# A change to a kernel

A Trainium2 kernel in Tile. Each change is traced through the code before it is run; then its result is given, and at the end why.

## The inputs

From the reference program:

~~~python
D_MODEL = 1024
BATCH = 1
SEQ = 512
DEPTH = 2
GRID_W = 64
CTX_LEN = 256
QBLOCK = 128
ROPE_THETA = 10000.0
NORM_EPS = 1e-6
NEG_INF = -1e30
DIFF_HEADS = 4
DIFF_QK_DIM = 32
DIFF_V_DIM = 64
SWA_Q_HEADS = 4
SWA_KV_HEADS = 2
SWA_HEAD_DIM = 64
WINDOW = 128
MLA_HEADS = 4
MLA_Q_RANK = 192
MLA_KV_RANK = 128
MLA_NOPE_DIM = 64
MLA_ROPE_DIM = 32
MLA_V_DIM = 64
GQA_Q_HEADS = 4
GQA_KV_HEADS = 2
GQA_HEAD_DIM = 64
FFN_DIM = 2816
CONV_WIDTH = 3
N_MOD = 6
DIFF_COLS = 4 * DIFF_HEADS * DIFF_QK_DIM + DIFF_HEADS * DIFF_V_DIM
SWA_COLS = (SWA_Q_HEADS + 2 * SWA_KV_HEADS) * SWA_HEAD_DIM
MLA_COLS = MLA_Q_RANK + MLA_KV_RANK + MLA_ROPE_DIM
GQA_COLS = (GQA_Q_HEADS + 2 * GQA_KV_HEADS) * GQA_HEAD_DIM
IN_COLS = DIFF_COLS + SWA_COLS + MLA_COLS + GQA_COLS
MIX_WIDTH = (DIFF_HEADS * DIFF_V_DIM + SWA_Q_HEADS * SWA_HEAD_DIM
             + MLA_HEADS * MLA_V_DIM + GQA_Q_HEADS * GQA_HEAD_DIM)
kernel_name = "hybrid_head_group_diffusion_trunk"
def setup_inputs(seed: int = 0) -> dict:
    key = jax.random.key(seed)
    keys = iter(jax.random.split(key, 32))
    L, D = DEPTH, D_MODEL
    def normal(shape, scale):
        return jax.random.normal(next(keys), shape, jnp.float32) * scale
    def gain(shape):
        return 1.0 + normal(shape, 0.05)
    return {
        "x": normal((BATCH, SEQ, D), 1.0),
        "c": normal((BATCH, D), 1.0),
        "ctx": normal((BATCH, CTX_LEN, D), 1.0),
        "c_ctx": normal((D,), 1.0),
        "w_mod": normal((L, D, N_MOD * D), 0.5 * D ** -0.5),
        "b_mod": normal((L, N_MOD * D), 0.01),
        "g_mix_pre": gain((L, D)),
        "g_mix_post": gain((L, D)),
        "g_ffn_pre": gain((L, D)),
        "g_ffn_post": gain((L, D)),
        "w_in": normal((L, D, IN_COLS), D ** -0.5),
        "diff_lam_q1": normal((L, DIFF_QK_DIM), 0.1),
        "diff_lam_k1": normal((L, DIFF_QK_DIM), 0.1),
        "diff_lam_q2": normal((L, DIFF_QK_DIM), 0.1),
        "diff_lam_k2": normal((L, DIFF_QK_DIM), 0.1),
        "diff_g_sub": gain((L, DIFF_V_DIM)),
        "swa_sink": normal((L, SWA_Q_HEADS), 1.0),
        "mla_g_q": gain((L, MLA_Q_RANK)),
        "mla_g_kv": gain((L, MLA_KV_RANK)),
        "mla_w_uq": normal((L, MLA_Q_RANK, MLA_HEADS * (MLA_NOPE_DIM + MLA_ROPE_DIM)), MLA_Q_RANK ** -0.5),
        "mla_w_ukv": normal((L, MLA_KV_RANK, MLA_HEADS * (MLA_NOPE_DIM + MLA_V_DIM)), MLA_KV_RANK ** -0.5),
        "gqa_g_q": gain((L, GQA_HEAD_DIM)),
        "gqa_g_k": gain((L, GQA_HEAD_DIM)),
        "w_out": normal((L, MIX_WIDTH, D), MIX_WIDTH ** -0.5),
        "ffn_w_up": normal((L, D, 2 * FFN_DIM), D ** -0.5),
        "ffn_conv_w": normal((L, CONV_WIDTH, 2 * FFN_DIM), CONV_WIDTH ** -0.5),
        "ffn_conv_b": normal((L, 2 * FFN_DIM), 0.01),
        "ffn_w_down": normal((L, FFN_DIM, D), FFN_DIM ** -0.5),
    }
def setup_inputs(seed=0):
    import zlib
    import numpy as np
    out = dict(_drawn_inputs(seed))
    spreads = {}
    factors = {'g_mix_pre': 2.896,
     'g_ffn_post': 2.824,
     'diff_lam_k1': 3.392,
     'diff_lam_q2': 6.309,
     'diff_lam_k2': 8.0,
     'diff_g_sub': 13.042,
     'swa_sink': 64.0,
     'mla_g_q': 8.0,
     'mla_g_kv': 6.954,
     'gqa_g_q': 8.0,
     'gqa_g_k': 8.0,
     'ffn_conv_b': 8.0}
    for name, (base, spread) in spreads.items():
        noise = np.random.default_rng([zlib.crc32(name.encode()), seed]).standard_normal(out[name].shape)
        drawn = base * np.exp(spread * noise) if base else spread * noise
        out[name] = jnp.asarray(drawn.astype(out[name].dtype))
    for name, factor in factors.items():
        out[name] = (out[name] * factor).astype(out[name].dtype)
    return out
~~~

## The kernel

This version passes the check below. Parts that the changes do not touch are left out, as marked.

~~~python
import math
from contextlib import ExitStack
import numpy as np
import concourse.bacc as bacc
import concourse.bass as bass
import concourse.tile as tile
from concourse import mybir
from concourse.bass_utils import run_bass_kernel_spmd
F32 = mybir.dt.float32
F32R = mybir.dt.float32r
AF = mybir.ActivationFunctionType
ALU = mybir.AluOpType
AX = mybir.AxisListType
PSUM = bass.MemoryType.PSUM
DRAM = bass.MemoryType.DRAM
P = 128
D = 1024
KD = D // P
S = 512
C = 256
T = S + C
L = 2
FFN = 2816
NF = FFN // P
EPS = 1e-6
NEG = -1e30
def _rot_rows(nheads, dim, half):
    n = dim // 4
    return [(h, a, half, i) for h in range(nheads) for a in range(2) for i in range(n)]
def _rot_cols(base, heads, dim):
    n = dim // 4
    out = []
    for half in range(2):
        for h in heads:
            for a in range(2):
                for i in range(n):
                    out.append(base + h * dim + a * 2 * n + half * n + i)
    return out
# ... lines 39 to 58 left out
DQ0, DK0, DQ1, DK1, SQ0, SQ1, SK, GQ0, GQ1, GK, ML0, ML1, ML2 = range(13)
def _take(w, cols):
    cols = np.asarray(cols)
    out = np.zeros(w.shape[:-1] + (len(cols),), w.dtype)
    ok = cols >= 0
    out[..., ok] = w[..., cols[ok]]
    return out
def _ktiles(w):
    lead = w.shape[:-2]
    k = w.shape[-2] // P
    return np.moveaxis(w.reshape(lead + (k, P, w.shape[-1])), -3, -2)
def _col(v):
    lead = v.shape[:-1]
    return np.moveaxis(v.reshape(lead + (v.shape[-1] // P, P)), -1, 0).reshape(P, -1)
PC_LAYER = {}
_o = 0
for _n, _w in (("gmp", 8), ("gmo", 8), ("gfp", 8), ("gfo", 8), ("bm", 48), ("w0", 44), ("w1", 44), ("w2", 44),
               ("cb", 44), ("gsub", 1), ("gq", 1), ("gk", 1), ("mq", 2), ("mkv", 1), ("sink", 4)):
    PC_LAYER[_n] = (_o, _w)
    _o += _w
PC_N = _o
def _tables():
# ... lines 81 to 83 left out
    def make(dim):
        n = dim // 4
        inv = (np.float32(10000.0) ** (-np.arange(n, dtype=np.float32) / np.float32(n))).astype(np.float32)
        r = np.arange(64) % (2 * n)
        a, i = r // n, r % n
        ang = np.where(a[:, None] == 0, row[None], col[None]).astype(np.float32) * inv[i][:, None]
        c, s = np.cos(ang).astype(np.float32), np.sin(ang).astype(np.float32)
        return np.concatenate([c, c], 0), np.concatenate([s, -s], 0)
# ... lines 92 to 99 left out
    m[:, 4] = np.where(k <= q, 0.0, NEG)
    mask = np.ascontiguousarray(m[:, 1:6]).reshape(P, 5 * P)
    sel = np.zeros((P, 4), np.float32)
    r = np.arange(P)
    for h in range(2):
        sel[:, h] = (r % 64) // 32 == h
        sel[:, 2 + h] = r // 64 == h
    return rope, mask, sel
def host_arrays(inp):
    f = {k: np.asarray(v) for k, v in inp.items()}
    a = {}
    xt = np.concatenate([f["x"][0].T, f["ctx"][0].T], 1)
    a["xt"] = xt.reshape(KD, P, T).transpose(1, 0, 2)
    a["cv"] = np.broadcast_to(np.stack([f["c"][0], f["c_ctx"]])[None], (P, 2, D))
# ... lines 114 to 116 left out
    a["winv"] = np.stack([_ktiles(_take(wi, t)) for t in (vd, vs)], 1)
    a["xn"] = np.concatenate([f["x"][0], f["ctx"][0]], 0).reshape(T // P, P, D)
    a["ct"] = np.stack([f["c"][0], f["c_ctx"]], 1).reshape(KD, P, 2).transpose(1, 0, 2)
    wm = f["w_mod"][0][:, :2 * D].reshape(KD, P, 2, 4, 256).transpose(3, 1, 0, 2, 4)
# ... lines 121 to 123 left out
    qn = [h * 96 + d for h in range(4) for d in range(64)]
    uqc = _take(uq, qn + [c + 64 if True else 0 for c in _rot_cols_mla()])
    uqp = np.zeros((L, 256, 384), np.float32)
    uqp[:, :192] = uqc
# ... lines 128 to 134 left out
    def put(name, l, v):
        o, w = PC_LAYER[name]
        pc[l][:, o:o + w] = np.asarray(v).reshape(P, w)
    r = np.arange(P)
    d64 = (r % 32) // 16 * 32 + (r // 64) * 16 + (r % 16)
    for l in range(L):
# ... lines 141 to 155 left out
        put("mkv", l, f["mla_g_kv"][l])
        put("sink", l, np.broadcast_to(f["swa_sink"][l][None], (P, 4)))
    a["pc"] = pc
    lam = np.stack([f["diff_lam_q1"], f["diff_lam_k1"], f["diff_lam_q2"], f["diff_lam_k2"]], 1)
    a["lam"] = np.broadcast_to(lam[None], (P,) + lam.shape)
    a["rope"], a["mask"], a["sel"] = _tables()
    a["ident"] = np.eye(P, dtype=np.float32)
    return {k: np.ascontiguousarray(v) for k, v in a.items()}
def _rot_cols_mla():
    out = []
    for half in range(2):
        for h in range(4):
            for ax in range(2):
                for i in range(8):
                    out.append(h * 96 + ax * 16 + half * 8 + i)
    return out
I32 = mybir.dt.int32
PB, PP = (5, 5), (3, 3)
ORDER = ("DQ0 DK0 late +4 Vd DQ1 SK d0 mask DK1 +3 SQ0 d1 +1 GK Vs +6 GQ0 SQ1 d2 cs0 cs1 GQ1 cs2 cs3 d3 +4 mla cg0 cg1 "
         "cg2 +4 mla cg3 +2 mla cl0 cl1 cl2 cl3 s0 s1 ctx s2 s3 g0 g1 g2 g3 l0 l1 l2 l3 rest out",
         "DQ0 Vd DK0 DK1 GQ0 mask Vs DQ1 SQ1 d0 SK d1 d2 GK GQ1 SQ0 d3 s0 s1 s2 mla mla g0 g1 g2 s3 mla out g3 "
         "l0 l1 l2 l3")
class Hidden:
    def __init__(self, pool, x=True, c=True):
        if x:
            self.x = [pool.tile([P, KD, S], F32R, tag="hx", name="hx") for _ in range(2)]
        if c:
            self.c = [pool.tile([P, KD, C], F32R, tag="hc", name="hc") for _ in range(2)]
    def seg(self, part, k, o, n):
        return self.x[part][:, k, o:o + n] if o < S else self.c[part][:, k, o - S:o - S + n]
class Prog:
    def __init__(self, tc, I, out, dump=None):
        self.tc, self.nc, self.I, self.out = tc, tc.nc, I, out
        self.dump = dump or {}
        self.ps = {}
    def pcc(self, l, name, j=0, n=1):
        o, _ = PC_LAYER[name]
        return self.pc[l][:, o + j:o + j + n]
    def split(self, src, hi, lo, eng):
        self.nc.scalar.activation(out=hi, in_=src, func=AF.Copy)
        eng.tensor_tensor(out=lo, in0=src, in1=hi.bitcast(F32), op=ALU.subtract)
    def weights(self, src, cols, pool=None, tags=("wh", "wl"), bufs=2, eng=None, raw="wr"):
        nc = self.nc
        raw = (self.wp if raw == "wr" else pool).tile([P, 1024], F32, tag=raw, bufs=2, name="wr")
        self.gate = nc.sync.dma_start(out=raw[:, :cols], in_=src)
        hi = (pool or self.wp).tile([P, 1024], F32R, tag=tags[0], bufs=bufs, name="wh")
        lo = (pool or self.wp).tile([P, 1024], F32R, tag=tags[1], bufs=bufs, name="wl")
        self.split(raw[:, :cols], hi[:, :cols], lo[:, :cols], eng or nc.gpsimd)
        return hi, lo
    def mm3(self, ps, lh, ll, rh, rl, first, last):
        mm = self.nc.tensor.matmul
        mm(ps, lh, rh, start=first, stop=False)
        mm(ps, lh, rl, start=False, stop=False)
        mm(ps, ll, rh, start=False, stop=last)
    def bank(self, tag):
        p, n, tag = (self.ps[tag] + (tag,))[:3]
        return p.tile([P, 512], F32, tag=tag, bufs=n, name=tag)
    def psum(self, st, name, **tags):
        p = st.enter_context(self.tc.tile_pool(name=name, bufs=1, space=PSUM, reuse_waits="tile"))
        self.ps.update({k: (p, v) for k, v in tags.items()})
    def wide(self, name, tag="A"):
        p, n = self.ps[tag]
        return p.tile([P, 1024], F32, tag=tag, bufs=n, name=name)
    def rsqrt(self, ss, n, inv):
        nc = self.nc
        v, y, w = (self.sp.tile([P, 12], F32, tag=t, bufs=2, name=t)[:, :n] for t in ("rs_v", "rs_y", "rs_w"))
# ... lines 222 to 233 left out
    def bcast(self, cols, nt, tag):
        ps = self.bank(tag)
        for t in range(nt):
            self.nc.tensor.matmul(ps[:, t * P:(t + 1) * P], cols(t), self.ident, start=True, stop=True)
        return ps
    def run(self):
        tc, nc, I = self.tc, self.nc, self.I
        with ExitStack() as st:
            cp = st.enter_context(tc.tile_pool(name="const", bufs=1))
# ... lines 243 to 246 left out
            self.wp = st.enter_context(tc.tile_pool(name="wp", bufs=2))
            self.hp = st.enter_context(tc.tile_pool(name="hp", bufs=2))
            self.sp = st.enter_context(tc.tile_pool(name="small", bufs=2))
            self.dp = st.enter_context(tc.tile_pool(name="dram", bufs=1, space=DRAM))
            self.xs = self.dp.tile([T // P, P, D], F32, name="xs")
            self.ys = [self.dp.tile([KD, P, T], F32, name=f"ys{l}") for l in range(L)]
            self.fc = self.dp.tile([C // P, P, D], F32, name="fc")
# ... lines 254 to 256 left out
    def layer(self, l, h):
# ... lines 258 to 260 left out
        with ExitStack() as st:
            with tc.tile_pool(name=f"mixa{l}", bufs=1, reuse_waits="tile") as ma:
                with ExitStack() as s2:
                    sp = s2.enter_context(ExitStack())
                    self.psum(sp, f"psM{l}", A=2, pj=1, po=1, tp=2)
                    if l == 0:
                        with tc.tile_pool(name="pre", bufs=1, reuse_waits="tile") as fp:
                            h = self.start(ma, fp)
                    self.mb = s2.enter_context(tc.tile_pool(name=f"mixb{l}", bufs=1, reuse_waits="tile"))
                    sq = s2.enter_context(ExitStack())
                    self.mq = sq.enter_context(tc.tile_pool(name=f"mixp{l}", bufs=1, reuse_waits="tile"))
                    self.mix(l, h, S if l else T, ma, sp, sq)
                self.psum(st, f"psD{l}", dn=2)
                with ExitStack() as s2:
                    self.psum(s2, f"psT{l}", tr=4)
                    h, up = self.wout(l, tiles, ma, s2.enter_context(tc.tile_pool(name=f"wo{l}", bufs=1, reuse_waits="tile")))
            with tc.tile_pool(name=f"ffn{l}", bufs=1, reuse_waits="tile") as fp:
                return self.ffn_main(l, tiles, fp, h, up)
    def start(self, ma, fp):
        nc, I, cp = self.nc, self.I, self.cp
        self.mods = [cp.tile([P, 6, KD, 2], F32, name=f"mods{l}") for l in range(L)]
        self.pc = [cp.tile([P, PC_N], F32, name=f"pc{l}") for l in range(L)]
        self.ident = cp.tile([P, P], F32, name="ident")
        self.onesp = cp.tile([P, P], F32, name="ones")
        self.ones = self.onesp[:, 0:1]
        nc.vector.memset(self.onesp, 1.0)
        ct = cp.tile([P, KD, 2], F32, name="ct")
# ... lines 288 to 290 left out
        def load(c):
            for k in (0, 4):
                w = fp.tile([P, 4, 512], F32, tag="wm0", bufs=4, name="wm0")
                self.gate = nc.sync.dma_start(out=w, in_=I["wm0"][c, :, k:k + 4])
                wm[c, k] = w
# ... lines 296 to 305 left out
        sc = self.sp.tile([P, KD, 2], F32, tag="sc0", bufs=1, name="sc0")
        sqs = [ma.tile([P, 6, 512], F32, tag="v", bufs=2, name="sqs") for _ in range(2)]
# ... lines 308 to 321 left out
        def shift(k, o, n):
            v = 0 if o < S else 1
            m = xt[k][:, o:o + n]
            b, a = self.mods[0][:, 0, k, v:v + 1], sc[:, k, v:v + 1]
            nc.scalar.activation(out=m, in_=m, func=AF.Identity, bias=b, scale=a)
            self.split(m, h.seg(0, k, o, n), h.seg(1, k, o, n), nc.gpsimd if v and k % 2 == 0 else nc.vector)
        ctr = fp.tile([P, KD, 4], F32R, name="ctr")
        self.split(ct, ctr[:, :, 0:2], ctr[:, :, 2:4], nc.vector)
        fold = fp.tile([4, 2], F32, name="fold")
# ... lines 331 to 333 left out
        for c in range(4):
# ... lines 335 to 355 left out
            row = fp.tile([4, 512], F32, tag="row", bufs=1, name="row")
# ... lines 357 to 378 left out
    def late(self):
        nc, I, cp = self.nc, self.I, self.cp
        self.identr = cp.tile([P, P], F32R, name="identr")
        nc.vector.tensor_copy(self.identr, self.ident)
        self.sel = cp.tile([P, 4], F32, name="sel")
        nc.sync.dma_start(out=self.sel, in_=I["sel"])
        for l in range(1, L):
            nc.sync.dma_start(out=self.pc[l], in_=I["pc"][l])
        self.lams()
    def dump_hl(self, name, h, n):
        o = self.dump[name]
        for k in range(KD):
            for x in range(2):
                for a, b in ((0, S), (S, C)):
                    self.nc.gpsimd.dma_start(out=o[x * D + k * P:x * D + (k + 1) * P, a:a + b], in_=h.seg(x, k, a, b).bitcast(F32))
    def lams(self):
        nc, cp = self.nc, self.cp
        lv = self.sp.tile([P, L, 4, 32], F32, tag="lamv", bufs=1, name="lamv")
        nc.sync.dma_start(out=lv, in_=self.I["lam"])
        self.lam, self.gsub = [], []
        for l in range(L):
            li = 0.8 - 0.6 * math.exp(-0.3 * l)
            pr = self.sp.tile([P, 2, 32], F32, tag="lpr", bufs=1, name="lpr")
            nc.vector.tensor_tensor(out=pr, in0=lv[:, l, 0:4:2, :], in1=lv[:, l, 1:4:2, :], op=ALU.mult)
            s = self.sp.tile([P, 2], F32, tag="ls", bufs=1, name="ls")
            nc.vector.tensor_reduce(out=s, in_=pr, axis=AX.X, op=ALU.add)
            nc.scalar.activation(out=s, in_=s, func=AF.Exp)
            lam = cp.tile([P, 1], F32, name=f"lam{l}")
# ... lines 407 to 409 left out
            g = cp.tile([P, 1], F32, name=f"gs{l}")
            nc.vector.tensor_scalar(out=g, in0=self.pcc(l, "gsub"), scalar1=1.0 - li, scalar2=None, op0=ALU.mult)
            self.gsub.append(g)
    def cond(self, fp):
        cb = [fp.tile([P, D], F32, name=f"cb{v}") for v in range(2)]
        for v in range(2):
            self.nc.sync.dma_start(out=cb[v], in_=self.I["cv"][:, v])
            self.nc.scalar.activation(out=cb[v], in_=cb[v], func=AF.Silu)
        return cb
    def mod_steps(self, fp, l, chunks, cb, bufs=2, vs=(0, 1), pool=lambda f, v: False):
        nc = self.nc
        out = []
        def one(ch, f, v, raw, last):
            m = self.mods[l][:, ch, f, v:v + 1]
            if pool(f, v):
                nc.gpsimd.tensor_tensor(out=raw, in0=raw, in1=cb[v], op=ALU.mult)
                nc.scalar.activation(out=raw, in_=raw, func=AF.Copy, accum_out=m)
            else:
                j = raw if last else fp.tile([P, D], mybir.dt.bfloat16, tag="junk", bufs=1, name="junk")
                nc.vector.scalar_tensor_tensor(out=j, in0=raw, scalar=1.0, in1=cb[v], op0=ALU.mult, op1=ALU.mult, accum_out=m)
        def step(ch, f, vv):
            def go():
                raw = fp.tile([P, D], F32, tag="wm", bufs=bufs, name="wm")
                nc.sync.dma_start(out=raw, in_=self.I["wmod"][l, ch, f])
                for v in vv:
                    one(ch, f, v, raw, v == vv[-1])
                m = self.mods[l][:, ch, f, 0:len(vv)]
                nc.vector.tensor_tensor(out=m, in0=m, in1=self.pcc(l, "bm", ch * KD + f).to_broadcast([P, len(vv)]), op=ALU.add)
            return go
# ... lines 439 to 442 left out
    def rms(self, src, pool):
        junk = pool.tile([P, D], mybir.dt.bfloat16, tag="sj", bufs=1, name="sj")
        ss = self.sp.tile([P, 1], F32, tag="ss", bufs=4, name="ss")
        self.nc.scalar.activation(out=junk, in_=src, func=AF.Square, accum_out=ss)
        return self.rsqrt(ss, 1, 1.0 / D)
    def gates(self, l, kind, t, cg, pool, bufs):
        nc = self.nc
        v = t >= 4
        if v not in cg:
            c = self.sp.tile([P, KD], F32, tag="gate", bufs=2, name="gate")
            nc.vector.tensor_tensor(out=c, in0=self.mods[l][:, 2 if kind == "mix" else 5, :, int(v)],
                                    in1=self.pcc(l, "gmo" if kind == "mix" else "gfo", 0, KD), op=ALU.mult)
            dg = pool.tile([P, D], F32, tag="dgs", bufs=1, name="dgs").rearrange("p (k f) -> p k f", k=KD)
            nc.gpsimd.tensor_tensor(out=dg, in0=self.ident.unsqueeze(1).to_broadcast([P, KD, P]),
                                    in1=c.unsqueeze(2).to_broadcast([P, KD, P]), op=ALU.mult)
            cg[v] = pool.tile([P, D], F32, tag="cg", bufs=bufs, name="cg")
# ... lines 459 to 463 left out
    def coefs(self, l, kind, tiles):
        c0, out = (0 if kind == "mix" else 3), {}
        for v in sorted({int(t >= 4) for t in tiles}, reverse=True):
            sc = self.sp.tile([P, KD], F32, tag="coef", bufs=2, name="coef")
            self.nc.vector.scalar_tensor_tensor(out=sc, in0=self.mods[l][:, c0 + 1, :, v], scalar=1.0,
                                                in1=self.pcc(l, "gmp" if kind == "mix" else "gfp", 0, KD), op0=ALU.add, op1=ALU.mult)
            out[v] = (sc, self.mods[l][:, c0, :, v])
        return out
    def post_norm(self, y, cg, xsrc, dst, pool, eng):
        nc = self.nc
        x = pool.tile([P, D], F32, tag="xr", bufs=2, name="xr")
        nc.sync.dma_start(out=x, in_=xsrc)
        rs = self.rms(y, pool)
        nc.vector.scalar_tensor_tensor(out=dst, in0=y, scalar=rs, in1=cg, op0=ALU.mult, op1=ALU.mult)
        eng.tensor_tensor(out=dst, in0=dst, in1=x, op=ALU.add)
    def pre_norm(self, x, t, coef, h, pool):
        rs = self.rms(x, pool)
        xn = pool.tile([P, D], F32, tag="dgs", bufs=1, name="xn")
        self.nc.scalar.activation(out=xn, in_=x, func=AF.Copy, scale=rs)
        return lambda: self.by_feature(xn, t, coef, h, pool)
    def by_feature(self, x, t, coef, h, pool):
        nc = self.nc
        sc, sh = coef
        o = t * P if t < 4 else (t - 4) * P
        hi, lo = (a[:, :, o:o + P] for a in (h.x if t < 4 else h.c))
        for i in (0, 4):
            ps = self.bank("tr")
            m = pool.tile([P, 4, P], F32, tag="m", bufs=2, name="m")
# ... lines 492 to 500 left out
    def proj(self, l, m, h, n, mp, early=False, scale=1.0, sq=None):
# ... lines 502 to 504 left out
        p = self.mq.tile([P, T], F32, tag="p", bufs=PP[self.l], name="p")
# ... lines 506 to 516 left out
    def rope(self, p, tab, mp, rows=None):
        nc = self.nc
        ct, st = (self.ropet[:, 0], self.ropet[:, 1]) if tab == 64 else (self.ropet[:, 2], self.ropet[:, 3])
        u = self.mq.tile([P, T], F32, tag="u", bufs=1, name="u")[:, :S]
# ... lines 521 to 530 left out
    def hilo(self, p, n, mp, a=0, b=P):
        f = self.mq.tile([P, 2, T], F32R, tag="f", bufs=1, name="f")
        hi, lo = f[:, 0], f[:, 1]
        self.split(p[a:b, :n], hi[a:b, :n], lo[a:b, :n], self.nc.gpsimd)
        return hi, lo
    def scratch(self):
        return self.dp.tile([2, P, T], F32, tag="sc", bufs=16, name="sc")
    def op(self, mp):
        return mp.tile([P, 2, T], F32R, tag="op", bufs=4, name="op")
    def headnorm(self, p, n, g, selcol, mp, pattern, tag, ut):
        nc = self.nc
        nt = n // P
        sq = self.mb.tile([P, T], F32, tag=ut, bufs=self.nb, name="sq")
        nc.scalar.activation(out=sq[:, :n], in_=p[:, :n], func=AF.Square)
        ss = self.bank(tag)
        for t in range(nt):
            nc.tensor.matmul(ss[:, 2 * t:2 * t + 2], sq[:, t * P:(t + 1) * P], self.sel[:, selcol:selcol + 2], start=True, stop=True)
        rs = self.rsqrt(ss[:, :2 * nt], 2 * nt, 1.0 / 64)
        self.spread(p, n, rs, g, pattern, mp, tag, ut)
    def spread(self, p, n, rs, g, pattern, mp, tag, ut):
        nc = self.nc
        nt = n // P
        le = (self.mq if ut == "u" else self.mb).tile([P, T], F32, tag=ut, bufs=1 if ut == "u" else self.nb, name="le")
# ... lines 554 to 562 left out
    def fullnorm(self, p, n, rs, g):
        for o, w in ((0, S), (S, C)):
            if o < n:
                rb = self.bcast(lambda t: rs[:, o // P + t:o // P + t + 1].to_broadcast([P, P]), w // P, "pj")
                self.nc.vector.scalar_tensor_tensor(out=p[:, o:o + w], in0=p[:, o:o + w], scalar=g, in1=rb[:, :w], op0=ALU.mult, op1=ALU.mult)
    def vweights(self, l, j):
        return [self.weights(self.I["winv"][l, j][:, 4 * i:4 * i + 4].rearrange("p k c -> p (k c)"), 1024,
                             eng=None if l or j else self.nc.vector) for i in range(2)]
    def vpair(self, ps, t0, ws, h):
        mm = self.nc.tensor.matmul
        for t in (t0, t0 + 1):
            o = ps[:, t % 2 * 256:(t % 2 + 1) * 256]
            for k in range(KD):
                wh, wl = (a[:, (k % 4) * 256:(k % 4 + 1) * 256] for a in ws[k // 4])
                hh, hl = (h.seg(x, k, t * P, P) for x in range(2))
                mm(o, hh, wh, start=k == 0, stop=False)
                mm(o, hh, wl, start=False, stop=False)
                mm(o, hl, wh, start=False, stop=k == KD - 1)
    def vproj(self, l, j, h, mp):
        vt = mp.tile([P, 6, 4, 2, 64], F32R, tag="v", bufs=2, name="vt")
        ws, done = self.earlyv if self.earlyv else (self.vweights(l, j), {})
        self.earlyv = None
        for t in ((4, 0, 2) if l else (0, 2, 4)):
            ps = done.get(t)
            if ps is None:
                ps = self.bank("pj" if l or j else "tp")
                self.vpair(ps, t, ws, h)
            self.vsplit(vt, t, ps)
        return vt
    def vsplit(self, vt, t, ps):
        src = ps.rearrange("p (t d) -> p t d", d=64)
        hi, lo = (vt[:, t:t + 2, :, x, :].rearrange("p t h d -> p (t h) d") for x in range(2))
        self.nc.scalar.activation(out=hi, in_=src, func=AF.Copy)
        self.nc.vector.tensor_tensor(out=lo, in0=src, in1=hi.bitcast(F32), op=ALU.subtract)
    def sums(self, parts, n, sel, width):
        nc = self.nc
        nt, w = n // P, sel.shape[1]
        ss = self.bank("pj")
        for t in range(nt):
            for i, (s, rows) in enumerate(parts):
                nc.tensor.matmul(ss[:, w * t:w * (t + 1)], s[:rows, t * P:(t + 1) * P], sel[:rows], start=i == 0, stop=i == len(parts) - 1)
        return self.rsqrt(ss[:, :w * nt], w * nt, 1.0 / width)
    def factors(self, rs, n, scale, name):
        f = self.sp.tile([P, 2, 12], F32, tag=name, bufs=2, name=name)
        self.nc.vector.tensor_scalar(out=f[:, 0, :n], in0=rs, scalar1=scale, scalar2=None, op0=ALU.mult)
        self.nc.vector.tensor_scalar(out=f[:, 1, :n], in0=rs, scalar1=-scale, scalar2=None, op0=ALU.mult)
        return f
    def rot(self, l, m, h, n, mp):
        nc = self.nc
        tab = 32 if m <= DK1 else 64
        early = m in (DQ0, DK0)
        sq = fac = None
        if m in (GK, GQ0, GQ1):
            sq = self.mq.tile([P, T], F32, tag="u", bufs=1, name="sq")
        if m in (GQ0, GQ1):
            p = self.proj(l, m, h, n, mp, scale=self.pcc(l, "gq"), sq=sq)
            fac = self.factors(self.sums([(sq, P)], n, self.sel[:, 0:2], 64), 2 * n // P, 0.125, "fq")
        elif m == GK:
            p = self.proj(l, m, h, n, mp, sq=sq)
            rs = self.sums([(sq, P)], n, self.sel[:, 0:2], 64)
            yield
            self.spread(p, n, rs, self.pcc(l, "gk"), 32, mp, "pj", "u")
        else:
            p = self.proj(l, m, h, n, mp, early, {DQ0: 32 ** -0.5, DQ1: 32 ** -0.5, SQ0: 0.125, SQ1: 0.125}.get(m, 1.0))
        self.rope(p, tab, mp)
        f = self.hilo(p, n, mp)
        sc = self.scratch()
# ... lines 630 to 634 left out
    def load32(self, sc, j, n, mp, order):
        o = self.op(mp)
        for b, hl in enumerate(order):
            self.gate = self.nc.sync.dma_start(out=o[32 * b:32 * b + 32, :, :n].bitcast(F32),
                                   in_=sc[hl, 64 * j:64 * j + 64, :n].rearrange("(j r) n -> r j n", r=32))
        return o
    def loadq(self, sc, c, mp):
        o = self.op(mp)
        for hl in range(2):
            self.nc.sync.dma_start(out=o[64 * hl:64 * hl + 64, :, c].bitcast(F32), in_=sc[hl, :, c].rearrange("(j r) n -> r j n", r=64))
        return o
    def loadk(self, sc, j, c, mp):
        o = self.op(mp)
        for b in range(2):
            self.gate = self.nc.sync.dma_start(out=o[64 * b:64 * b + 64, :, c].bitcast(F32), in_=sc[:, 64 * j:64 * j + 64, c].rearrange("h r n -> r h n"))
        return o
    def loadm(self, sc, r, rs, a, c, mp):
        o = self.op(mp)
        self.nc.sync.dma_start(out=o[0:64, :, c].bitcast(F32), in_=sc[:, 64 * r:64 * r + 64, c].rearrange("h r n -> r h n"))
        self.gate = self.nc.sync.dma_start(out=o[64:96, :, c].bitcast(F32), in_=rs[:, a:a + 32, c].rearrange("h r n -> r h n"))
        return o
    def softmax(self, mp, passes, qcol, keys, fac, sink=None, mask=None):
# ... lines 657 to 659 left out
        base = 0
        if mask is not None:
            base = S - (nk - C)
            segs = [(base, S - base, k0), (S, C, S)]
# ... lines 664 to 667 left out
        for o, w, c0 in segs:
            msk = mask is not None and o < S
            for i, (q, k, rows) in enumerate(passes):
                nc.tensor.matmul(full[:, o:o + w], q[:rows, qcol:qcol + P], k[:rows, c0:c0 + w], start=i == 0,
                                 stop=i == len(passes) - 1 and not msk)
            if msk:
                nc.tensor.matmul(full[:, o:o + w], self.identr, self.mask[:, mask:mask + w], start=False, stop=True)
        ps = full[:, base:base + nk]
        st = self.sp.tile([P, 4], F32, tag="st", bufs=8, name="st")
        mx, nm, rs, es = (st[:, i:i + 1] for i in range(4))
        if fac is None:
            nc.vector.tensor_reduce(out=nm, in_=ps[:, :nk], axis=AX.X, op=ALU.max, negate=True)
            if sink is not None:
                nc.vector.tensor_scalar(out=nm, in0=nm, scalar1=sink[1], scalar2=None, op0=ALU.min)
            scale = 1.0
        else:
# ... lines 684 to 686 left out
        pt = self.mb.tile([P, T], F32, tag="P", bufs=self.nb, name="P")
        nc.scalar.activation(out=pt[:, :nk], in_=ps[:, :nk], func=AF.Exp, bias=nm, scale=scale, accum_out=rs)
        if sink is not None:
            nc.scalar.activation(out=es, in_=sink[0], func=AF.Exp, bias=nm, scale=1.0)
            nc.vector.tensor_tensor(out=rs, in0=rs, in1=es, op=ALU.add)
        nc.vector.reciprocal(out=rs, in_=rs)
        return pt, rs
    def attend(self, l, mp, passes, vt, vh, yrow, y, chunks, fac=None, sink=None, banded=False, after=None, late=False):
        nc = self.nc
        for c in chunks:
            ctxq = c == 2
            keys = (S, C) if ctxq else ((c * P, 3 * P + C) if banded else (0, T))
            kts = [4, 5] if ctxq else ([c, c + 1, c + 2, 4, 5] if banded else list(range(6)))
            pos = {kt: i * P for i, kt in enumerate(kts)}
            ptile = []
            for j in range(2):
                qt = 2 * c + j
                m = (2 - qt + c) * P if banded and not ctxq else None
                fc = fac and fac(qt)
                a, ra = self.softmax(mp, passes[0], qt * P, keys, fc, sink, m)
                nk = keys[1]
                if len(passes) == 2:
                    b, rb = self.softmax(mp, passes[1], qt * P, keys, fc, sink, m)
                    nc.gpsimd.tensor_scalar(out=b[:, :nk], in0=b[:, :nk], scalar1=rb, scalar2=self.lam[l], op0=ALU.mult, op1=ALU.mult)
                    nc.vector.scalar_tensor_tensor(out=a[:, :nk], in0=a[:, :nk], scalar=ra, in1=b[:, :nk], op0=ALU.mult, op1=ALU.subtract)
                else:
                    eng = nc.vector if self.side else nc.gpsimd
                    eng.tensor_scalar(out=a[:, :nk], in0=a[:, :nk], scalar1=ra, scalar2=1.0, op0=ALU.mult, op1=ALU.mult)
                ptile.append(a)
            self.flush()
            self.beside(5.2)
            self.values(c, kts, pos, ptile, vt, vh, yrow, y)
            self.beside(5.2)
        if after and late:
            self.tail.append(after)
        elif after:
            after()
    def flush(self):
        while self.tail:
            self.tail.pop(0)()
    def beside(self, us):
        self.due += us
        while self.side and self.due > 0:
            self.due -= next(self.side, 1e9)
            if self.due < -1e8:
                self.side = None
    def values(self, c, kts, pos, ptile, vt, vh, yrow, y):
        nc = self.nc
        po = self.bank("po")
        n = 0
        total = 2 * len(kts)
        for i in range(0, len(kts), 2):
            pair = kts[i:i + 2]
            w = len(pair) * 256
            tp = self.bank("tp")
            for a, kt in enumerate(pair):
                for j in range(2):
                    nc.tensor.transpose(tp[:, a * 256 + j * P:a * 256 + (j + 1) * P], ptile[j][:, pos[kt]:pos[kt] + P], self.ident)
            ph = self.mb.tile([P, 512], F32R, tag="pth", bufs=4, name="pth")
            pl = self.mb.tile([P, 512], F32R, tag="ptl", bufs=4, name="ptl")
            self.split(tp[:, :w], ph[:, :w], pl[:, :w], nc.vector)
            for a, kt in enumerate(pair):
                vw = vt[:, kt, vh].rearrange("p x d -> p (x d)")
                for t in (ph, pl):
                    nc.tensor.matmul(po[:, :256], vw, t[:, a * 256:(a + 1) * 256], start=n == 0, stop=n == total - 1)
                    n += 1
        tmp = self.mb.tile([P, 256], F32, tag="to", bufs=1, name="to")[yrow:yrow + 64]
        dst = y[yrow:yrow + 64, c * 256:(c + 1) * 256]
        nc.scalar.activation(out=tmp, in_=po[64:128, :256], func=AF.Copy)
        nc.scalar.activation(out=dst, in_=po[0:64, :256], func=AF.Copy)
        nc.gpsimd.tensor_tensor(out=dst, in0=dst, in1=tmp, op=ALU.add)
    def yout(self, l, kt, y, c):
        self.nc.sync.dma_start(out=self.ys[l][kt][:, c], in_=y[:, c])
    def ytile(self, mp):
        return self.mb.tile([P, T], F32, tag="y", bufs=2, name="y")
    def mix(self, l, h, TQ, mp, sp, sq):
        tc, nc, I = self.tc, self.nc, self.I
        self.ropet = self.mq.tile([P, 4, S], F32, name="ropet")
        with tc.issue_after(self.gate.ins):
            nc.sync.dma_start(out=self.ropet, in_=I["rope"])
        nsink = self.sp.tile([P, 4], F32, tag="nsink", bufs=1, name="nsink")
        nc.vector.tensor_scalar(out=nsink, in0=self.pcc(l, "sink", 0, 4), scalar1=-1.0, scalar2=None, op0=ALU.mult)
        self.streams(l, h, TQ, mp, nsink, sp, sq)
    def streams(self, l, h, TQ, mp, nsink, sp, sq):
        sc, v, y, fac = {}, {}, {}, {}
        keys = (DK0, DK1, SK, GK)
        def P_(*ms):
            for m in ms:
                if isinstance(m, int):
                    g = self.rot(l, m, h, T if m in keys else TQ, mp)
                    if m == GK:
                        next(g)
                        held.append(g)
                        continue
                    sc[m], fac[m] = next(g)
                    while held:
                        sc[GK], _ = next(held.pop())
                else:
                    v[m] = self.vproj(l, "ds".index(m), h, mp)
        ops = {}
        held = []
        self.side, self.due = None, 0.0
        full = range(TQ // 256)
        X, CT = slice(0, S), slice(S, T)
        def diff(hd):
            half, hh = divmod(hd, 2)
            if hh == 0:
                y["d"] = self.ytile(mp)
            q = self.load32(sc[(DQ0, DQ1)[half]], hh, TQ, mp, (0, 0, 1, 1))
            k = self.load32(sc[(DK0, DK1)[half]], hh, T, mp, (0, 1, 0, 1))
            def fin(yt=y["d"]):
                self.headnorm(yt, TQ, self.gsub[l], 2, mp, 64, "po", "P")
                self.yout(l, half, yt, slice(0, TQ))
            self.attend(l, mp, [[(q[:, m], k[:, m], P)] for m in range(2)], v["d"], hd, 64 * hh, y["d"], full, after=fin if hh else None, late=True)
        def grouped(kind, hd, chunks, cq, ck):
            j, r = divmod(hd, 2)
            kb, qb = (SK, (SQ0, SQ1)[j]) if kind == "s" else (GK, (GQ0, GQ1)[j])
            if r == 0:
                ops[kind, "k"] = self.loadk(sc[kb], j, ck, mp)
                ops[kind, "q"] = self.loadq(sc[qb], cq, mp)
                y[kind] = self.ytile(mp)
            q, k = ops[kind, "q"], ops[kind, "k"]
            ps = [[(q[:, r], k[:, 0], P), (q[:, r], k[:, 1], P)]]
            after = (lambda yt=y[kind]: self.yout(l, (2 if kind == "s" else 6) + j, yt, cq)) if r else None
            if kind == "s":
                self.attend(l, mp, ps, v["s"], j, 64 * r, y[kind], chunks, sink=(self.pcc(l, "sink", hd), nsink[:, hd:hd + 1]), banded=True, after=after)
            else:
                fq = fac[qb]
                self.attend(l, mp, ps, v["s"], 2 + j, 64 * r, y[kind], chunks, lambda t: [fq[:, i, 2 * t + r:2 * t + r + 1] for i in range(2)], after=after)
        def stage():
            return self.mb.tile([P, T], F32, tag="P", bufs=self.nb, name="yr")
        def latent(hd, chunks, cq, ck):
            pr, r = divmod(hd, 2)
            if r == 0:
                y["m"] = self.ytile(mp)
            k = self.loadm(mla["k"][pr], r, mla["kr"], 0, ck, mp)
            q = self.loadm(mla["q"][pr], r, mla["qr"], 32 * hd, cq, mp)
            self.attend(l, mp, [[(q[:, 0], k[:, 0], 96), (q[:, 0], k[:, 1], 96), (q[:, 1], k[:, 0], 96)]], mla["v"], hd,
                        64 * r, y["m"], chunks, lambda t: [mla["f"][:, i, t:t + 1] for i in range(2)],
                        after=(lambda yt=y["m"]: self.yout(l, 4 + pr, yt, cq)) if r else None)
            if hd == 1 and cq == X:
                self.out_operands(l, mp, S, "v", lambda: self.wp.tile([P, 1024], F32, tag="wr", bufs=2, name="yr"))
        rest = []
        def more(k):
            if l:
                return
            with self.tc.issue_after(self.gate.ins):
                if not rest:
                    rest.extend(self.mod_steps(self.mq, 0, (2, 4, 3), self.cb, 3, pool=lambda f, v: v))
                    self.left = 3 * KD
                for _ in range(k):
                    if self.left:
                        rest[3 * KD - self.left]()
                        self.left -= 1
        def mask():
            raw = self.mq.tile([P, T], F32, tag="p", bufs=PP[self.l], name="mraw")
            self.mask = self.mb.tile([P, 5 * P], F32R, name="mask")
            self.nc.sync.dma_start(out=raw[:, :5 * P], in_=self.I["mask"])
            self.nc.gpsimd.tensor_copy(self.mask, raw[:, :5 * P])
        mla = {}
        ms = self.mla(l, h, TQ, mp, mla)
        def late():
            with self.tc.issue_after(self.gate.ins):
                if not l:
                    self.cb = self.cond(self.mq)
                self.late()
        def first_out():
            self.wo = [self.weights(self.I["wout"][l, k], D) for k in self.order[:2]]
        def mla_step():
            self.flush()
            next(ms)
        def ctx():
            self.flush()
            sq.close()
            sp.close()
            self.psum(sp, f"psN{l}", A=2, pj=2, po=1, tp=1)
            self.ps["tr"] = self.ps["pj"] + ("pj",)
            self.side = self.context(l)
        def side_rest():
            self.beside(1e6)
        blocks = ("DQ0", "DK0", "DQ1", "DK1", "SQ0", "SQ1", "SK", "GQ0", "GQ1", "GK")
        for step in ORDER[l].split():
            a, b = step[0], step[1:]
            if step in blocks:
# ... lines 871 to 873 left out
            elif b[-1:].isdigit():
                a, hd, part = (b[0], int(b[1:]), ((2,), CT, CT)) if a == "c" else (a, int(b), ((0, 1), X, slice(0, T)))
                {"d": lambda hd, *_: diff(hd), "l": latent, "s": lambda *x: grouped("s", *x), "g": lambda *x: grouped("g", *x)}[a](hd, *part)
            else:
                {"Vd": lambda: P_("d"), "Vs": lambda: P_("s"), "late": late, "mask": mask, "mla": mla_step, "out": first_out,
                 "ctx": ctx, "rest": side_rest}[step]()
        self.flush()
        for _ in range(4):
            self.out_operands(l, mp, S, "op", stage)
    def rot_scratch(self, f, n, a, rows, w):
        sc = self.scratch()
        nc = self.nc
        for hl in range(2):
            for x in range(2):
                if rows == 64:
                    nc.sync.dma_start(out=sc[hl].rearrange("(j x i) n -> x j i n", x=2, i=16)[x][:, :, :n], in_=f[hl][64 * x:64 * x + 64, :n].bitcast(F32))
                else:
                    nc.sync.dma_start(out=sc[hl, 16 * x:16 * x + 16, :n], in_=f[hl][64 + 32 * x:80 + 32 * x, :n].bitcast(F32))
        return sc
    def mla(self, l, h, TQ, mp, res):
        nc, I = self.nc, self.I
        sk = self.mq.tile([P, T], F32, tag="u", bufs=1, name="sk")
        ckv = self.proj(l, ML2, h, T, mp, sq=sk)
        rkv = self.sums([(sk, P)], T, self.ones, 128)
        sq = self.mq.tile([P, 2, T], F32, tag="f", bufs=1, name="sq")
        c1 = self.proj(l, ML1, h, T, mp, scale=self.pcc(l, "mq", 1), sq=sq[:, 1])
        self.fullnorm(ckv, T, rkv, self.pcc(l, "mkv"))
        c0 = self.proj(l, ML0, h, TQ, mp, scale=self.pcc(l, "mq"), sq=sq[:, 0])
        res["f"] = self.factors(self.sums([(sq[:, 0], P), (sq[:, 1], 64)], TQ, self.ones, 192), TQ // P, 96 ** -0.5, "fm")
        tmp = [self.hp.tile([P, KD * S], F32R, tag="hx", name="mt") for _ in range(2)]
        kvh, kvl, cqh, cql = (tmp[0][:, i * T:(i + 1) * T] for i in range(4))
        cq = [(cqh, cql), [tmp[1][:, i * T:(i + 1) * T] for i in range(2)]]
        self.split(ckv, kvh, kvl, nc.vector)
        self.rope(c1, 32, mp, rows=64)
# ... lines 908 to 911 left out
        vt = mp.tile([P, 6, 4, 2, 64], F32R, tag="v", bufs=2, name="vt")
        for t in range(6):
# ... lines 914 to 916 left out
            c = slice(t * P, (t + 1) * P)
            self.mm3(o, kvh[:, c], kvl[:, c], wkh[:, 256:512], wkl[:, 256:512], True, True)
            if t % 2:
                self.vsplit(vt, t - 1, ps)
        res["v"] = vt
        self.split(c0[:, :TQ], cqh[:, :TQ], cql[:, :TQ], nc.vector)
        self.split(c1[:64, :TQ], *(a[:64, :TQ] for a in cq[1]), nc.vector)
        res["k"] = []
        for pr in range(2):
            m = slice(pr * P, (pr + 1) * P)
            res["k"].append(self.parts(lambda ps, o, w: self.mm3(ps[:, :w], wkh[:, m], wkl[:, m], kvh[:, o:o + w], kvl[:, o:o + w], True, True), T, mp))
        yield
        wqh, wql = self.weights(I["wuq"][l].rearrange("p k c -> p (k c)"), 768)
        def up(ps, o, w, m):
            for k in range(2):
                c = slice(k * 384 + m * P, k * 384 + (m + 1) * P)
                r = P if k == 0 else 64
                self.mm3(ps[:, :w], wqh[:r, c], wql[:r, c], cq[k][0][:r, o:o + w], cq[k][1][:r, o:o + w], k == 0, k == 1)
        qr = self.mq.tile([P, T], F32, tag="p", bufs=PP[self.l], name="qr")
        for o, w in ((0, S), (S, C)):
# ... lines 937 to 944 left out
    def parts(self, make, n, mp):
        nc = self.nc
        f = self.mq.tile([P, 2, T], F32R, tag="f", bufs=1, name="f")
        for o, w in ((0, S), (S, C)):
            if o < n:
                ps = self.bank("pj")
                make(ps, o, w)
                self.split(ps[:, :w], f[:, 0, o:o + w], f[:, 1, o:o + w], nc.vector)
        sc = self.scratch()
        nc.sync.dma_start(out=sc[:, :, :n].rearrange("h p n -> p h n"), in_=f[:, :, :n].bitcast(F32))
        return sc
    def token_mm(self, ps, ah, al, bh, bl, first, last):
        mm = self.nc.tensor.matmul
        for i, (a, b) in enumerate(((ah, bh), (ah, bl), (al, bh))):
            for c in (slice(0, 512), slice(512, 1024)):
                mm(ps[:, c], a, b[:, c], start=first and i == 0, stop=last and i == 2)
    order = (0, 1, 2, 3, 6, 7, 4, 5)
    def out_operands(self, l, mp, TQ, tag, stage):
        if not self.yh or len(self.yh) == KD:
            self.yh = {}
        t = self.op(mp).rearrange("p x n -> p (x n)") if tag == "op" else mp.tile([P, 4 * T], F32R, tag="v", bufs=2, name="yv")
        for i in range(0, t.shape[1] // T, 2):
            k = self.order[len(self.yh)]
            self.yh[k] = hi, lo = [t[:, (i + x) * T:(i + x + 1) * T] for x in range(2)]
            raw = stage()
            self.nc.sync.dma_start(out=raw[:, :TQ], in_=self.ys[l][k][:, :TQ])
            self.split(raw[:, :TQ], hi[:, :TQ], lo[:, :TQ], self.nc.vector)
    def wout(self, l, tiles, ma, wop):
        nc, I = self.nc, self.I
        TQ = P * len(tiles)
# ... lines 975 to 977 left out
        self.out_operands(l, ma, TQ, "v", lambda: wop.tile([P, D], F32, tag="x1", bufs=2, name="yr"))
# ... lines 979 to 984 left out
        for i, t in enumerate(tiles):
# ... lines 986 to 993 left out
            x = wop.tile([P, D], F32, tag="x1", bufs=2, name="x1")
# ... lines 995 to 1012 left out
    def up_part(self, m, ps, w, h, *segs):
        hi, lo = w
        for o, n in segs:
            for k in range(KD):
                hh, hl = (h.seg(x, k, o, n) for x in range(2))
                self.mm3(ps[:, o % S:o % S + n], hi[:, k * P:(k + 1) * P], lo[:, k * P:(k + 1) * P], hh, hl, k == 0, k == KD - 1)
    def conv(self, l, m, ps, W, pool):
        nc = self.nc
        u = pool.tile([P, W], F32, tag="ut", bufs=4, name="ut")
        nc.scalar.activation(out=u, in_=ps[:, :W], func=AF.Identity, bias=self.pcc(l, "cb", m), scale=self.pcc(l, "w1", m))
        nc.vector.scalar_tensor_tensor(out=u[:, 1:W], in0=ps[:, 0:W - 1], scalar=self.pcc(l, "w0", m), in1=u[:, 1:W],
                                       op0=ALU.mult, op1=ALU.add)
        nc.vector.scalar_tensor_tensor(out=u[:, 0:W - 1], in0=ps[:, 1:W], scalar=self.pcc(l, "w2", m), in1=u[:, 0:W - 1],
                                       op0=ALU.mult, op1=ALU.add)
        return u
    def glu(self, uv, W, pool, bufs):
        nc = self.nc
        a, v = uv
        nc.scalar.activation(out=a, in_=a, func=AF.Silu)
        nc.vector.tensor_tensor(out=a, in0=a, in1=v, op=ALU.mult)
        gh, gl = (pool.tile([P, W], F32R, tag=t, bufs=bufs, name=t) for t in ("gh", "gl"))
        self.split(a, gh, gl, nc.gpsimd)
        return gh, gl
    def context(self, l):
        nc, I = self.nc, self.I
        ct = (4, 5)
        with self.tc.tile_pool(name="cw", bufs=1, reuse_waits="tile") as pool:
            yc = pool.tile([P, KD, 2, C], F32R, name="yc")
            for i in range(0, KD, 2):
                k = self.order[i]
                raw = pool.tile([P, 2, C], F32, tag="yr", bufs=2, name="yr")
# ... lines 1044 to 1055 left out
            for t in ct:
                x = pool.tile([P, D], F32, tag="x1", bufs=2, name="x1")
# ... lines 1058 to 1063 left out
        with self.tc.tile_pool(name="cf", bufs=1, reuse_waits="tile") as pool:
            acc = {t: pool.tile([P, D], F32, tag="acc", bufs=2, name="acc") for t in ct}
# ... lines 1066 to 1094 left out
    def ffn_main(self, l, tiles, fp, h, early):
        nc, I = self.nc, self.I
        last = l == L - 1
        acc = {t: fp.tile([P, D], F32, tag="x", bufs=6, name="acc") for t in tiles}
# ... lines 1099 to 1104 left out
        up = su.enter_context(self.tc.tile_pool(name=f"up{l}", bufs=1, reuse_waits="tile"))
        for gi, sz in enumerate(sizes):
# ... lines 1107 to 1131 left out
            if fin:
                su.close()
                self.psum(su, f"psU{l}", tr=4)
                up = su.enter_context(self.tc.tile_pool(name=f"fin{l}", bufs=1, reuse_waits="tile"))
# ... lines 1136 to 1142 left out
            for t in both if fin else tiles:
                if t >= 4:
                    y = fp.tile([P, D], F32, tag="x", bufs=6, name="acc")
# ... lines 1146 to 1169 left out
        if not last:
            self.earlyv = self.vweights(l + 1, 0), {}
            raw = self.wp.tile([P, 1024], F32, tag="wr", bufs=2, name="vr")
# ... lines 1173 to 1181 left out
def kernel(**inputs):
    arrays = host_arrays(inputs)
    nc = bacc.Bacc("TRN2", target_bir_lowering=False, num_devices=1, dynamic_dma_scratch_size=1024)
    I = {k: nc.dram_tensor(k, a.shape, mybir.dt.from_np(a.dtype), kind="ExternalInput").ap() for k, a in arrays.items()}
    out = nc.dram_tensor("out", [S // P, P, D], F32, kind="ExternalOutput").ap()
    with tile.TileContext(nc, schedule_with_timeline_sim=True) as tc:
        Prog(tc, I, out).run()
    r = run_bass_kernel_spmd(nc, [arrays], core_ids=[0])
    o = np.asarray(r.results[0]["out"])
    return o.reshape(1, S, D)
~~~

## The check

Each version is built for the chip and then run in the instruction-level simulator with its race detector on. The run must end, and the outputs must be finite and agree with the reference within bounds. A version can fail by a data race, a semaphore race, a deadlock, NaN or inf, wrong values, a read of memory that it has not written, or a refusal by the build. The simulator fills memory that was never written with NaN and refuses most reads of bytes that still belong to an earlier tile. Tile gives a tile its slot at its first write; tiles of one tag take their slots in the order in which the code first writes them, while other ready work may be reordered; a deadlock over slots is found when the kernel is built.

## Change 1, to the kernel above

~~~diff
--- before.py
+++ after.py
@@ -171,8 +171,8 @@
     return out
 I32 = mybir.dt.int32
 PB, PP = (5, 5), (3, 3)
-ORDER = ("DQ0 DK0 late +4 Vd DQ1 SK d0 mask DK1 +3 SQ0 d1 +1 GK Vs +6 GQ0 SQ1 d2 cs0 cs1 GQ1 cs2 cs3 d3 +4 mla cg0 cg1 "
-         "cg2 +4 mla cg3 +2 mla cl0 cl1 cl2 cl3 s0 s1 ctx s2 s3 g0 g1 g2 g3 l0 l1 l2 l3 rest out",
+ORDER = ("DQ0 DK0 late +4 Vd DQ1 SK d0 mask DK1 +3 SQ0 d1 +1 GK Vs +6 GQ0 SQ1 d2 cs0 cs1 GQ1 d3 +4 mla s0 cs2 cs3 s1 mla cg0 cg1 "
+         "s2 cg2 cg3 +4 mla cl0 cl1 s3 cl2 cl3 g0 +2 ctx g1 g2 g3 l0 l1 l2 l3 rest out",
          "DQ0 Vd DK0 DK1 GQ0 mask Vs DQ1 SQ1 d0 SK d1 d2 GK GQ1 SQ0 d3 s0 s1 s2 mla mla g0 g1 g2 s3 mla out g3 "
          "l0 l1 l2 l3")
 class Hidden:
@@ -714,9 +714,9 @@
                     eng.tensor_scalar(out=a[:, :nk], in0=a[:, :nk], scalar1=ra, scalar2=1.0, op0=ALU.mult, op1=ALU.mult)
                 ptile.append(a)
             self.flush()
-            self.beside(5.2)
+            self.beside(7.0)
             self.values(c, kts, pos, ptile, vt, vh, yrow, y)
-            self.beside(5.2)
+            self.beside(7.0)
         if after and late:
             self.tail.append(after)
         elif after:
@@ -800,30 +800,31 @@
             self.attend(l, mp, [[(q[:, m], k[:, m], P)] for m in range(2)], v["d"], hd, 64 * hh, y["d"], full, after=fin if hh else None, late=True)
         def grouped(kind, hd, chunks, cq, ck):
             j, r = divmod(hd, 2)
+            key = kind, chunks
             kb, qb = (SK, (SQ0, SQ1)[j]) if kind == "s" else (GK, (GQ0, GQ1)[j])
             if r == 0:
-                ops[kind, "k"] = self.loadk(sc[kb], j, ck, mp)
-                ops[kind, "q"] = self.loadq(sc[qb], cq, mp)
-                y[kind] = self.ytile(mp)
-            q, k = ops[kind, "q"], ops[kind, "k"]
+                ops[key, "k"] = self.loadk(sc[kb], j, ck, mp)
+                ops[key, "q"] = self.loadq(sc[qb], cq, mp)
+                y[key] = self.ytile(mp)
+            q, k = ops[key, "q"], ops[key, "k"]
             ps = [[(q[:, r], k[:, 0], P), (q[:, r], k[:, 1], P)]]
-            after = (lambda yt=y[kind]: self.yout(l, (2 if kind == "s" else 6) + j, yt, cq)) if r else None
+            after = (lambda yt=y[key]: self.yout(l, (2 if kind == "s" else 6) + j, yt, cq)) if r else None
             if kind == "s":
-                self.attend(l, mp, ps, v["s"], j, 64 * r, y[kind], chunks, sink=(self.pcc(l, "sink", hd), nsink[:, hd:hd + 1]), banded=True, after=after)
+                self.attend(l, mp, ps, v["s"], j, 64 * r, y[key], chunks, sink=(self.pcc(l, "sink", hd), nsink[:, hd:hd + 1]), banded=True, after=after)
             else:
                 fq = fac[qb]
-                self.attend(l, mp, ps, v["s"], 2 + j, 64 * r, y[kind], chunks, lambda t: [fq[:, i, 2 * t + r:2 * t + r + 1] for i in range(2)], after=after)
+                self.attend(l, mp, ps, v["s"], 2 + j, 64 * r, y[key], chunks, lambda t: [fq[:, i, 2 * t + r:2 * t + r + 1] for i in range(2)], after=after)
         def stage():
             return self.mb.tile([P, T], F32, tag="P", bufs=self.nb, name="yr")
         def latent(hd, chunks, cq, ck):
             pr, r = divmod(hd, 2)
             if r == 0:
-                y["m"] = self.ytile(mp)
+                y["m", chunks] = self.ytile(mp)
             k = self.loadm(mla["k"][pr], r, mla["kr"], 0, ck, mp)
             q = self.loadm(mla["q"][pr], r, mla["qr"], 32 * hd, cq, mp)
             self.attend(l, mp, [[(q[:, 0], k[:, 0], 96), (q[:, 0], k[:, 1], 96), (q[:, 1], k[:, 0], 96)]], mla["v"], hd,
-                        64 * r, y["m"], chunks, lambda t: [mla["f"][:, i, t:t + 1] for i in range(2)],
-                        after=(lambda yt=y["m"]: self.yout(l, 4 + pr, yt, cq)) if r else None)
+                        64 * r, y["m", chunks], chunks, lambda t: [mla["f"][:, i, t:t + 1] for i in range(2)],
+                        after=(lambda yt=y["m", chunks]: self.yout(l, 4 + pr, yt, cq)) if r else None)
             if hd == 1 and cq == X:
                 self.out_operands(l, mp, S, "v", lambda: self.wp.tile([P, 1024], F32, tag="wr", bufs=2, name="yr"))
         rest = []
~~~

### Trace

1. Hunks in order.
 - `ORDER[0]`: reorders the layer 0 steps. It affects when tags `op` (4 slots), `y` (2), `v` (2) and `wm`, the PSUM tags and the `mla` generator are used. `ORDER[1]` is unchanged.
 - `attend`: both `self.beside(5.2)` become `7.0`, the amount added to `due` for the `context` generator.
 - `grouped`: `ops` and `y` are keyed by `(kind, chunks)`.
 - `latent`: `y["m"]` becomes `y["m", chunks]`. No tile shape or `bufs` count changes.

2. Step parsing and counts. Layer 0 tokens after `GQ1`: `d3 +4 mla s0 cs2 cs3 s1 mla cg0 cg1 s2 cg2 cg3 +4 mla cl0 cl1 s3 cl2 cl3 g0 +2 ctx g1 g2 g3 l0 l1 l2 l3 rest out`.
 - `mla` appears three times, as before, so `next(ms)` is called the same number of times.
 - The `+` counts are 4+3+1+6+4+4+2 = 24, which equals `3 * KD`.
 - Every head d0-3, cs0-3, cg0-3, cl0-3, s0-3, g0-3 and l0-3 occurs once. No head is lost or doubled.

3. Are the new keys legal and filled before use? For `cs2` the part is `((2,), CT, CT)`, for `s0` it is `((0, 1), X, slice(0, T))`. The tuples `(2,)` and `(0, 1)` hash. The slices are not in the key.
 - s0 has `divmod(0, 2)` = (0, 0), so it sets `ops[("s",(0,1)),"k"]`, `"q"` and `y`.
 - cs2 is j=1, r=0 and sets the entries under `("s",(2,))`; cs3 reads those.
 - s1 is j=0, r=1 and reads the `(0,1)` entries that s0 made; cs2 did not touch them. Under the old key `"s"` s1 would have read cs2's operands, which is what the rename prevents.
 - cg0/cg1, then s2 between, then cg2/cg3: kinds differ. s3 reads s2's entries after cl0/cl1.
 - `yt=y[key]` is a default argument, bound at definition, and `after` runs inside `attend` at once since `late` is False. Each head's output reaches its own tile.

4. Can the `op` tag run out of four slots? Number the tiles from s0, two per load pair.
 - s0: 1,2. cs2: 3,4, both pairs live, total four. cs3 ends 3,4; s1 ends 1,2.
 - cg0: 5,6, ended by cg1. s2: 7,8, held to s3. cg2: 9,10, four slots at most with 7,8; ended by cg3.
 - cl0: 11,12 beside 7,8. cl1: 13,14 need 11,12 back, and cl0's matmuls precede cl1 in code and need no later tile.
 - s3 ends 7,8; cl2 and cl3 take pairs in turn; g0 takes 19,20, ended by g1 after `ctx`.
 - Before s0, d3 took two tiles, read only by d3, which stands earlier.
 The most held by unfinished owners is four, and each new pair waits only on readers written before it. No cycle arises.

5. The `y` tag with two slots.
 - d2 takes Ya; cs0 takes Yb, ended by cs1's `yout`. d3 finishes Ya, but `fin` goes to `self.tail`.
 - The next steps are `+4` and `mla`; `mla_step` begins with `self.flush()`, so `headnorm` and `yout` of Ya are issued before s0.
 - s0 takes Yc, cs2 takes Yd: both earlier tiles are finished in code order. cs3 ends Yd, s1 ends Yc.
 - cg0 Ye, ended by cg1. s2 Yf, held to s3. cg2 Yg, ended by cg3; cl0 Yh, ended by cl1. After s3: cl2, ended by cl3; then g0, ended by g1.
 At most two are open. The fear that d3's deferred tail would hold Ya past Yd's first write is closed by that flush.

6. Sources of the moved heads.
 - s0 reads `sc[SK]`, `sc[SQ0]`, `v["s"]` and `self.mask`; SK, SQ0, Vs and `mask` all precede it. s2 and cs2 need `sc[SQ1]`, placed before d2.
 - cg0 needs `sc[GK]`, filled by `sc[GK], _ = next(held.pop())` in the GQ0 step. `fac[GQ0]` and `fac[GQ1]` use `bufs=2`, so both stay live.
 - cl0 needs `mla["q"]`, `"qr"`, `"kr"`. Parts of `mla` are left out, but all three `next(ms)` calls precede cl0, as in the old order.

7. The `v` tag. `mla`'s `vt` follows v d and v s, so it needs v d released; d3, its last reader, still stands before the first `mla`. The `"v"` tile in `out_operands` after l1 needs v s released; its last readers are s3 and g3, both before l0. The order is kept. The `hx` tiles taken by `mt` follow GQ1, the last non-`mla` projection, as before.

8. Does `ctx` close something still needed? `sq.close()` frees `mixp`: `ropet`, `cb`, `wm`, `junk`, `p`, `u`, `f`. The last `+2` is before `ctx`, and the last `mla` too. g1 after `ctx` uses `ops` tiles from `mp`, `y` from `mb` and `fq` from `sp`, none in `mixp`. `sp.close()` frees psM; g0 holds no PSUM tile across steps, since `values` copies `po` into `dst` before returning. psN has A, pj, po, tp in 4+2+1+1 = 8 banks, unchanged. The two late mod steps fill `mods` chunk 3 before `context` starts.

9. `ys` rows read by `context`. It is partly left out, but it works on context columns. Every `c` head and the diff `fin` have issued `yout` before `ctx`, so these writes are recorded before the reads are traced. X and CT slices of one `ys` tile are written by separate DMAs to disjoint columns.

10. The pace. `beside` adds to `due` even with `side` None. Chunks before `ctx`: 12 diff, 12 context, 8 for s0-s3, 2 for g0 = 34, times 14.0 = 476; previously 28 times 10.4 = 291. So the first `beside` after `ctx` starts from a larger `due`. Could that break an ordering? The generator yields only sequence code; at the end `next(self.side, 1e9)` drives `due` under -1e8 and `side` becomes None. `side_rest` finishes the rest either way. The attend tiles held across the burst (`P`, operands) are in `mb` and `mp`; the printed tags of `context` are in its own pools. The step closes as far as printed lines show.

11. `issue_after` for the moved `+4` and `+2`: `self.gate` is then a `loadk` of cg2 and of g0, both earlier sync DMAs. The edges point backwards only.

12. Weighing. Values, slots and closes all line up. The riskiest new access is s1 and s3 reading operands held across other heads; `key = kind, chunks` and the four-slot count close it. What remains is the unseen part of `context` in that burst. The forecast is a pass.

Verdict before the run: it passes the check (chance of passing: 84 in 100).

### Result

The version passed the check. It also gave the right result on a Trainium2 chip.

## Why change 1 passed

A near version read memory that it had not written, or went out of bounds:

~~~text
RuntimeError: Attempt to read data for sbuf tensor op_3152 (id: 438) accessed memory that's potentially conflicting with
  - op_2457 (line 539, 
~~~

From that version to this one (the hunks that bear on the fault; one other is left out):

~~~diff
--- before.py
+++ after.py
@@ -801,17 +801,18 @@
         def grouped(kind, hd, chunks, cq, ck):
             j, r = divmod(hd, 2)
+            key = kind, chunks
             kb, qb = (SK, (SQ0, SQ1)[j]) if kind == "s" else (GK, (GQ0, GQ1)[j])
             if r == 0:
-                ops[kind, "k"] = self.loadk(sc[kb], j, ck, mp)
-                ops[kind, "q"] = self.loadq(sc[qb], cq, mp)
-                y[kind] = self.ytile(mp)
-            q, k = ops[kind, "q"], ops[kind, "k"]
+                ops[key, "k"] = self.loadk(sc[kb], j, ck, mp)
+                ops[key, "q"] = self.loadq(sc[qb], cq, mp)
+                y[key] = self.ytile(mp)
+            q, k = ops[key, "q"], ops[key, "k"]
             ps = [[(q[:, r], k[:, 0], P), (q[:, r], k[:, 1], P)]]
-            after = (lambda yt=y[kind]: self.yout(l, (2 if kind == "s" else 6) + j, yt, cq)) if r else None
+            after = (lambda yt=y[key]: self.yout(l, (2 if kind == "s" else 6) + j, yt, cq)) if r else None
             if kind == "s":
-                self.attend(l, mp, ps, v["s"], j, 64 * r, y[kind], chunks, sink=(self.pcc(l, "sink", hd), nsink[:, hd:hd + 1]), banded=True, after=after)
+                self.attend(l, mp, ps, v["s"], j, 64 * r, y[key], chunks, sink=(self.pcc(l, "sink", hd), nsink[:, hd:hd + 1]), banded=True, after=after)
             else:
                 fq = fac[qb]
-                self.attend(l, mp, ps, v["s"], 2 + j, 64 * r, y[kind], chunks, lambda t: [fq[:, i, 2 * t + r:2 * t + r + 1] for i in range(2)], after=after)
+                self.attend(l, mp, ps, v["s"], 2 + j, 64 * r, y[key], chunks, lambda t: [fq[:, i, 2 * t + r:2 * t + r + 1] for i in range(2)], after=after)
         def stage():
             return self.mb.tile([P, T], F32, tag="P", bufs=self.nb, name="yr")
~~~

The riskiest place is the new stretch `s0 cs2 cs3 s1`. s0 loads the pair that s1 must share, and cs2 loads another pair of the same kind in between. `key = kind, chunks` separates them: s0 fills the entries under `("s", (0, 1))`, cs2 those under `("s", (2,))`. s1 therefore reads s0's q, k and y.

The near version kept `ops[kind, "q"]`, `ops[kind, "k"]` and `y[kind]`. There cs2 replaces s0's entries, and s1, with `r` equal to 1 and loading nothing, takes cs2's tiles. cs2 loaded q and k only in columns `slice(S, T)`, while s1's `softmax` reads q from column 0 and k in 0 to 512 as well. Those bytes of the slot were never written by cs2's tile and still hold an earlier `op` tile's data. The message says that: a read of `op_3152` meets memory of `op_2457`; likely cs2's tile and an earlier owner of its slot. The rule comes from the stated check, which refuses bytes of an earlier tile, and the message shows it.

s1 is the only head crossed this way: s2 and s3 have no `cs` head between them. Slots also suffice: at most four `op` and two `y` tiles are open.

The trace in hindsight. The forecast was right. Step 3 decided it: it named s1 reading cs2's operands under the old key, which is the near version's failure. The recount agrees: 24 mod steps, four open `op` tiles, two `y` tiles, 8 banks, and 34 chunks giving 476 against 28 giving 291. Steps 6 to 10 rested in part on left-out lines of `mla`, `mod_steps` and `context`; the pass settles the doubt about the burst after `ctx` for this schedule, and the chip result was right as well.

To carry over. When a reorder interleaves two column ranges of one head kind, check that each dictionary entry shared between a loading head and a later head has a key that the step between them cannot overwrite, and compare the columns loaded with those read.
